# A change to a kernel

A Trainium2 kernel in raw Bass. Each change is traced through the code before it is run; then its result is given, and at the end why.

## The inputs

From the reference program:

~~~python
D_MODEL = 1024
BATCH = 1
SEQ = 256
DEPTH = 2
CHUNK = 64
N_MIXERS = 2
N_LAYERS_A = (DEPTH + 1) // 2
N_LAYERS_B = DEPTH // 2
A_HEADS = 8
A_HEAD_DIM = 64
A_V_DIM = 2 * A_HEAD_DIM
Q_BLOCK = 128
T5_BUCKETS = 32
T5_MAX_DIST = 1024
B_HEADS = 16
B_HEAD_DIM = D_MODEL // B_HEADS
LEFT_CHUNKS = 8
BAND = (LEFT_CHUNKS + 1) * CHUNK
MAX_REL = 256
N_EXPERTS = 16
N_GROUPS = 4
E_PER_GROUP = N_EXPERTS // N_GROUPS
TOPK_GROUPS = 1
TOP_K = 2
D_FF_EXPERT = 512
NORM_EPS = 1e-6
NEG_INF = -1e30
DEPTH_2 = 1
GRID_W = 64
CTX_LEN = 256
HEAD_DIM = 64
EPS = 1e-6
A_WIDTH = D_MODEL // 4
A_HEADS_2 = A_WIDTH // HEAD_DIM
A_CHUNK = 128
B_WIDTH = D_MODEL // 2
B_HEADS_2 = B_WIDTH // HEAD_DIM
B_KV_HEADS = 2
B_GROUP = B_HEADS_2 // B_KV_HEADS
B_KV_WIDTH = B_KV_HEADS * HEAD_DIM
ROPE_AXIS_DIM = HEAD_DIM // 2
ROPE_BASE = 10000.0
C_WIDTH = D_MODEL // 4
C_HEADS = C_WIDTH // HEAD_DIM
C_CHUNK = 64
MIX_WIDTH = A_WIDTH + B_WIDTH + C_WIDTH
OFF_B = 2 * A_WIDTH
OFF_KV = OFF_B + B_WIDTH
def setup_inputs(seed=0):
    out = dict(first_inputs(seed))
    for name, value in second_inputs(seed + 1).items():
        if name != "x":
            out[name + "_2"] = value
    return out
def setup_inputs(seed=0):
    import zlib
    import numpy as np
    out = dict(_drawn_inputs(seed))
    spreads = {}
    factors = {'norm_mix_g': 4.008,
     'a_q_gain': 5.161,
     'a_k_gain': 3.963,
     'a_subln_g': 2.673,
     'b_q_gain': 8.0,
     'b_k_gain': 8.0,
     'b_rel_bias': 4.716,
     'ctx_2': 4.488,
     'b_mod_2': 3.204,
     'norm1_w_2': 8.0,
     'b_s_2': 8.0,
     'q_norm_w_2': 8.0,
     'k_norm_w_2': 8.0,
     'hgrn_norm_w_2': 8.0,
     'norm2_w_2': 4.99,
     'b_grp_2': 7.396,
     'b_exp_2': 45.439}
    for name, (base, spread) in spreads.items():
        noise = np.random.default_rng([zlib.crc32(name.encode()), seed]).standard_normal(out[name].shape)
        drawn = base * np.exp(spread * noise) if base else spread * noise
        out[name] = __import__('jax').numpy.asarray(drawn.astype(out[name].dtype))
    for name, factor in factors.items():
        out[name] = (out[name] * factor).astype(out[name].dtype)
    return out
~~~

## The kernel

This version passes the check below. Parts that the changes do not touch are left out, as marked.

~~~python
from contextlib import ExitStack
import math
import numpy as np
import concourse.bass as bass
from concourse import mybir
F32 = mybir.dt.float32
BF16 = mybir.dt.bfloat16
I32 = mybir.dt.int32
U32 = mybir.dt.uint32
ALU = mybir.AluOpType
ACT = mybir.ActivationFunctionType
AX = mybir.AxisListType
P = 128
D = 1024
KT = D // P
S = 256
# ... lines 17 to 104 left out
def program(nc, x, c, ada_w, ada_b, norm_mix_g, norm_ffn_g, t5_bias, a_w_qkv, a_q_gain, a_k_gain, a_lambda,
# ... lines 106 to 109 left out
    with ExitStack() as ctx:
# ... lines 111 to 114 left out
        ring = [sb(f"ring{s}", [P, KT * CHUNK]) for s in range(NSLOT)]
        xT = sb("xT", [P, KT, S])
        hh = sb("hh", [P, KT, 2 * S])
        sq = sb("sq", [P, KT * S])
        cst, cst2 = sb("cst", [P, N_CST]), sb("cst2", [32, N_CST2])
        vec = sb("vec", [P, N_VEC])
        csil, csil2 = sb("csil", [P, KT, 63]), sb("csil2", [P, KT, 64])
        modrow = sb("modrow", [P, CHUNK])
        mod = sb("mod", [P, 3, N_MOD])
        modc = sb("modc", [P, 2 * KT])
        gain1, affine = sb("gain1", [P, 3, KT]), sb("affine", [P, 3, 2 * KT])
        gain2 = affine[:, :, 0:KT]
        affine_rows = sb("affine_rows", [P, 2, KT])
        gainc = sb("gainc", [P, KT])
        qscale = sb("qscale", [P, 4])
        rt, rstd = sb("rt", [P, S]), sb("rstd", [P, S])
        rw, rb = sb("rw", [P, KT, 16]), sb("rb", [P, 16])
        rw2, rb2 = sb("rw2", [P, KT, 36]), sb("rb2", [P, 36])
        eps, table = sb("eps", [P, 1]), sb("table", [1, 1])
        nlam = sb("nlam", [P, 1])
        lift = sb("lift", [1, 37])
        stat = sb("stat", [P, 4, 12])
        nit = sb("nit", [P, 4], I32)
        arena = sb("arena", [P, 14592])
        def view(at, *shape):
            n = int(np.prod(shape))
            v = arena[:, at:at + n]
            if len(shape) == 2:
                v = v.rearrange("p (a b) -> p a b", a=shape[0])
            elif len(shape) == 3:
                v = v.rearrange("p (a b c) -> p a b c", a=shape[0], b=shape[1])
            elif len(shape) == 4:
                v = v.rearrange("p (a b c d) -> p a b c d", a=shape[0], b=shape[1], c=shape[2])
            return v
        vecrow = view(10240, 2, P)
        t5row = arena[0:8, 10496:11008]
        lamrow = arena[0:1, 11008:11264]
        lamtmp = arena[0:1, 11264:11400]
        bucket = arena[0:32, 11400:11912]
        t5b = arena[0:32, 11912:11920]
        raw = view(0, 16, S)
        v_tok = view(4096, TT, D)
        bias = view(6144, 16, S)
        rt_o, rstd_o = view(8192, S), view(8448, S)
        s_sb = view(10240, 3, 2, P + S)
        probT = [view(12544 + 1024 * n, 2, 2, S) for n in range(2)]
        h_tok = view(0, TT, D)
        x_sel = view(2048, KT, 2 * SLOTS)
        hid, hidT = view(3072, FF), view(3584, FT, 2 * SLOTS)
# ... lines 164 to 169 stand in the diff
        gate_part = arena[:, 5632:6022].bitcast(BF16).rearrange("p (n t e) -> p n t e", n=3, t=TT)
        gate_now = arena[:, 6024:6030].bitcast(BF16).rearrange("p (n t a) -> p n t a", n=3, t=TT)
        gate_col = view(6032, 1)
        ident_part = arena[:, 6040:6104].bitcast(BF16)
        slot_of, gate_of = view(6144, TT, 130), view(6404, TT, 130)
        r0 = 6664
        ctx_tok = view(7300, TT, D)
        ws = view(9348, 4, P)
        bs = arena[0:1, 9860:10372]
        cT = view(10372, KT, S)
        uT, vm = view(0, 2, S), view(512, TT, S)
        q2, k2, vb = view(1024, 4, S), view(2048, 512), view(2560, 4, P)
        dm = view(2048, 4, P)
        bsub, dmT = view(3072, 2, 2, S), view(3072, 2, 4, P)
        mixT = view(4096, 2, S)
        epad, qq = view(4096, 2, 2, S), view(4096, 2, 2, S)
        qh, sc_rows, sc = view(5120, 2, S), view(5120, S), view(5376, 2, P)
        vh, gs = view(5632, 4, S), view(6656, 2, S)
        kd, sq_q = view(7168, 2, 512), view(7168, 4, S)
        o2, sq_k = view(8192, 2, S), view(8192, 512)
        osq, vm_sq, vm_stat = view(8728, 2, S), view(8728, TT, S), view(8704, 24)
        rope_tmp = view(8728, 2, S)
        step, decay = view(9240, 2, 2, NSUB), view(14468, 2, 2, NSUB)
        wsT = view(9348, 4, P)
        z, p2 = view(10372, 2, 2, 2 * S), view(10372, 2, 2, 512)
        key_tok, pT2 = view(12420, 2, 2, 4, P), view(12420, 2, 4, S)
        zrow = modrow[0:1, 0:P]
        shift_cols = modrow[:, 0:KT * 32].rearrange("p (k m) -> p k m", k=KT)
        shift_row = arena[:, 12544:13056]
        rstd_tok = stat[:, 3, 0:TT]
        LK = z
        lnb = sq[:, :].rearrange("p (a b c) -> p a b c", a=2, b=2)
        oT = hh[:, :, S:2 * S]
        ymix = hh[:, :, 0:S]
        by_part = lambda a: a.bitcast(BF16).rearrange("p (n t k c) -> p n t k c", n=a.shape[1] // D, t=TT, c=P)
        halves = ymix.bitcast(BF16).rearrange("p k (n c) -> p n k c", c=P)
        lowest, top, lower = by_part(arena[:, 12420:13444]), by_part(sq[:, 512:1536]), by_part(arena[:, 12544:14592])
        def tok_part(l, n, t):
            if l == 1:
                return lowest[:, 0, t] if n == 2 else halves[:, 2 * n + t]
            return top[:, 0, t] if n == 0 else lower[:, n - 1, t]
        def K(at, n=P, rows=P):
            return cst[0:rows, at:at + n]
        def heads_to(n):
            return K(C_SEL + 30 - 2 * n, 32)
        ident, ones = K(C_ID), K(C_ONE)
        bank = [ctx.enter_context(nc.psum_tensor(f"bank{i}", [P, 512], F32)) for i in range(2)]
        pair = [ctx.enter_context(nc.psum_tensor(f"pair{i}", [P, 2, 512], F32)) for i in range(2)]
        b = [bank[0][:, :], bank[1][:, :], pair[0][:, 0, :], pair[0][:, 1, :], pair[1][:, 0, :], pair[1][:, 1, :]]
        bank6 = ctx.enter_context(nc.psum_tensor("bank6", [P, 512], F32))
        bank7 = ctx.enter_context(nc.psum_tensor("bank7", [P, 512], F32))
# ... lines 221 to 227 left out
        affine_left = view(4640, 2 * KT)
# ... lines 229 to 248 left out
        scores_ps, s_added, max_ready, exp_ready, prob_ready = (sem(n) for n in ("scores_ps", "s_added", "max_ready", "exp_ready", "prob_ready"))
        turn_ps, probT_ready, pv_ps, o_ready = (sem(n) for n in ("turn_ps", "probT_ready", "pv_ps", "o_ready"))
# ... lines 251 to 266 left out
        for l in range(3):
            MOE.append({n: sem(f"{n}_{l}") for n in (
                "pick_ready", "gathered", "sel_a", "sel_b", "gate_ps", "gate_ready", "spread_ps", "up_ps",
                "hid_ready", "hid_turned", "hidT_ready", "down_ps", "y_top", "y_rest", "comb_ps", "added")})
# ... lines 271 to 366 left out
        spare = (view(8324, KT * CHUNK), hh[:, :, :].rearrange("p k n -> p (k n)"))
# ... lines 368 to 375 left out
        def _(sp):
# ... lines 377 to 445 left out
            def experts(l):
# ... lines 447 to 464 left out
                elif l == 2:
# ... lines 466 to 532 left out
            for t in range(TT):
                sp.wait_ge(out_tok, 2 * (t + 1))
                sp.dma_start(out[0, t * P:(t + 1) * P, :], sq[:, t * D:(t + 1) * D]).then_inc(out_done, 16)
            sp.wait_ge(out_done, 16 * TT)
        score2_pair = lambda u: pair[0 if u == 0 else (u - 1) % 2]
        sums, sums_last = (b[7], b[4], b[0], b[1]), (b[7], b[4], b[3], b[2])
        def cols(t):
            return slice(t * P, (t + 1) * P)
# ... lines 541 to 589 left out
        def route_layout(E):
            at, r = r0, {}
            for name, shape in (("score", (TT, 16)), ("sel", (TT, 16)), ("sums", (TT * GROUPS, 6)), ("logits", (TT, 36)),
# ... lines 593 to 596 left out
                r[name] = view(at, *shape)
# ... lines 598 to 609 left out
        def _(pe):
# ... lines 611 to 662 left out
            def idle_products(n, o):
                for _ in range(n):
                    mm(o[:, 0:S], ones, cst[:, C_ID:C_ID + S], start=True, stop=True)
# ... lines 666 to 703 left out
            def attention_layer(l):
# ... lines 705 to 732 left out
                def spread(v, group):
# ... lines 734 to 838 left out
                spread(0, 0)
                project(11, 1)
                spread(1, 0)
# ... lines 842 to 869 left out
                spread(0, 1)
                mods(B[0])
                spread(1, 1)
# ... lines 873 to 912 left out
                idle_products(1, b[7])
# ... lines 914 to 923 left out
            def route(l):
                E = EXPERTS[l]
                n = WIDTH[l]
                idle_products(1, b[7])
# ... lines 928 to 937 left out
                idle_products((4, 5, 3)[l], b[7])
# ... lines 939 to 942 left out
                idle_products(1, b[6])
            def experts(l):
# ... lines 945 to 957 left out
                    last.then_inc(M["gathered"], 1)
                def arrived(j, c, m, first=False, h=0):
                    q = place(l, c, m)
                    if l == 1:
                        pe.wait_ge(M["full"][2 * q + h], 32 * (4 * j + c) + 32)
                    elif h == 0:
                        turns = 3 * j + (3 * c + m) // 4
                        pe.wait_ge(M["full"][q], 32 * turns + (64 if q == 0 and not first else 32))
                def project(j, c, m, first=False):
                    i = 4 * j + c
                    if m == 0:
                        pe.wait_ge(M["sel_a"], i + 1)
                    for k in range(KT):
                        if k % 4 == 0:
                            arrived(j, c, m, first, k // 4)
                        if m == 0 and k == 4:
                            pe.wait_ge(M["sel_b"], i + 1)
                        for a in range(2):
                            last = mm(b[2 + m][half(a), :], x_sel[:, k, half(a)], expert_slot(l, a, c, m)[:, k, :],
                                      start=(k == 0), stop=(k == KT - 1))
                        if k == KT - 1 or (k == 3 and (first or l == 1)):
                            last.then_inc(M["up_ps" if m else "gate_ps"], 1)
                def spread_out(i):
                    pe.wait_ge(M["pick_ready"], 2 * i + 3)
                    for t in range(TT):
                        mm(b[6][:, cols(t)], pick_part[:, t, :], ident_part, start=True, stop=True)
                    for t in range(TT):
                        for n in range(3):
                            for a in range(2):
                                last = mm(b[6][half(a), S:S + 1], pick_part[:, t, half(a)], gate_now[:, n, t, a:a + 1],
                                          start=(n + t == 0), stop=(n == 2 and t == TT - 1))
                    last.then_inc(M["spread_ps"], 1)
                def down(j, c, last_pair):
                    parts = 2 if l == 1 else 1
                    wide = FT // parts
                    for h in range(parts):
                        arrived(j, c, 2, False, h)
                        for n in range(2):
                            if last_pair and h == 0 and n == 1:
                                pe.wait_ge(M["gate_ready"], 3 * (4 * j + c) + 3)
                            for f in range(h * wide, (h + 1) * wide):
                                for a in range(2):
                                    last = mm(b[5 + n][half(a), :], hidT[:, f, half(a)],
                                              expert_slot(l, a, c, 2)[:, f, n * 512:(n + 1) * 512],
                                              start=(f == 0), stop=(f == FT - 1))
                            if h + n >= 1 or parts == 1:
                                last.then_inc(M["down_ps"], 1)
                def combine(i, banks, rs=range(4)):
                    if rs[0] == 0:
# ... lines 1007 to 1014 stand in the diff
                        last.then_inc(M["comb_ps"], 1)
                pe.wait_ge(h_tok_ready, turn(h_tok_ready, 4))
                pe.wait_ge(M["pick_ready"], 1)
                gather_first(0)
                gather_first(1)
                E = EXPERTS[l]
                for t in range(TT):
                    last = mm(b[7][:, 2 * E:3 * E], ones, route_mask(l)[:, t, :], start=(t == 0), stop=(t == TT - 1))
                last.then_inc(rank_ps, 1)
                project(0, 0, 0, True)
                spread_out(0)
                pe.wait_ge(n_ready, l + 1)
                if l == 1:
                    pe.wait_ge(table_in, 64)
                    pe.wait_ge(score_ready, 2)
                    pe.wait_ge(col_ready, AFFINE_ROWS[l])
                    turn_tokens(lambda t, k: ctx_tok[:, t, cols(k)], turned, context_banks)
                m = pe.value_load(nit[0:1, 2:3], min_val=1, max_val=ROUNDS * EXPERTS[l] // 8 - 1)
                def pair_of(j, c, last_pair=False, next_last=False):
                    i = 4 * j + c
                    hid_bank = b[2] if last_pair else b[4]
                    project(j, c, 1)
                    if last_pair:
                        combine(i - 1, sums, (0, 1))
                    else:
                        pe.wait_ge(M["added"], 4 * i + 1)
                    if l == 1 and c == 0:
                        pe.wait_ge(act_step, 4)
                    if not last_pair:
                        pe.wait_ge(M["pick_ready"], 2 * i + 4)
                        pe.wait_ge(parts_ready, TT * l + TT)
                        gather(0)
                    pe.wait_ge(M["hid_ready"], i + 1)
                    for f in range(FT):
                        last = nc.tensor.transpose(hid_bank[:, cols(f)], hid[:, cols(f)], ident)
                    last.then_inc(M["hid_turned"], 1)
                    if last_pair:
                        combine(i - 1, sums, (2, 3))
                    else:
                        pe.wait_ge(M["added"], 4 * i + 2)
                        gather(1)
                    pe.wait_ge(M["hidT_ready"], i + 1)
                    if l == 1 and last_pair:
                        pe.wait_ge(rt_ready, 5)
                    down(j, c, last_pair)
                    if last_pair:
# ... lines 1061 to 1067 stand in the diff
                        spread_out(i + 1)
                with pe.Fori(0, m) as j:
                    for c in range(4):
                        pair_of(j, c)
                for c in range(4):
                    if l == 1 and c == 3:
                        summed_squares(28, b[5])
                    pair_of(m, c, c == 3, c == 2)
                if l == 1:
                    pe.wait_ge(h_ready, turn(h_ready, KT))
                    decay_part(0, S)
                if l == 0:
                    shift_rows(1)
                pe.wait_ge(M["added"], m * 16 + 18)
            def turn_tokens(src, last_sem, banks=b[1:5]):
                for k in range(KT):
                    for t in range(TT):
                        last = nc.tensor.transpose(banks[k // 2][:, cols(k % 2 * TT + t)], src(t, k), ident)
                    if k % 2 == 1:
                        last.then_inc(last_sem, 1)
            def hybrid():
                x0, x1 = b[4], b[5]
                def part(o, n, mms, first=0, last_k=KT):
                    w = chunk_in(in_at + IN_ORDER.index(n))
                    for k in range(first, last_k):
                        lhs, rhs = mms(w, k)
                        last = mm(o, lhs, rhs, start=(k == 0), stop=(k == KT - 1))
                    if last_k == KT:
                        last.then_inc(in_proj, 1)
                def first_part(idx, n, mms):
                    pe.wait_ge(in_ready, idx - 3)
                    part(b[idx % 4][:, 0:S], n, mms)
                def key_in():
                    part(x0, 2, lambda w, k: (w[:, k, 0:P], hh[:, k, :]))
                def query_in(j, first=0, last_k=KT):
                    if first == 0:
                        if j == 0:
                            pe.wait_ge(act_step, 7)
                        else:
                            pe.wait_ge(in_ready, EVAC["k"] + j - 1)
                    part((x1, x0)[j % 2][:, 0:S], 1, lambda w, k: (w[:, k, cols(j)], hh[:, k, 0:S]), first, last_k)
                def value_in(n, t):
                    w = chunk_in(in_at + 2)
                    if t == 0:
                        pe.wait_ge(in_ready, EVAC["q2"] if n == 0 else EVAC["vb0"])
                    for k in range(KT):
                        last = mm(x1[:, cols(t)], hh[:, k, cols(2 * n + t)], w[:, k, P:2 * P], start=(k == 0), stop=(k == KT - 1))
                    if t == 1:
                        last.then_inc(in_proj, 1)
# ... lines 1117 to 1185 left out
                def scores(u):
# ... lines 1187 to 1191 left out
                    elif u == 2:
                        pe.wait_ge(dmT_ready, 4)
                    else:
                        pe.wait_ge(exp_ready, 16 + max(u - 1, 1))
                    for m in range(2):
                        last = mm(score2_pair(u)[:, m, :], q2[half(m), p_, cols(qt)], kd[half(m), p_ // 2, :],
# ... lines 1198 to 1261 left out
                def out_first(n, only=None):
                    if only == 1:
                        pass
                    elif n == 0:
# ... lines 1266 to 1344 left out
                steps(7)
                value_in(0, 1)
                norm_sums()
                pe.wait_ge(state_ready, SUB + 1)
                updates(0, 1)
                updates(1, 0)
                steps(8)
                value_in(1, 0)
                steps(9)
                value_in(1, 1)
                spread_queries(0)
                spread_queries(1)
                steps(10)
                spread_keys()
                mix_value_in(0, 0, 4)
                steps(11)
                mix_value_in(0, 4, KT)
                rotate_queries(0)
                steps(12)
                rotate_queries(1)
                steps(13)
                rotate_keys()
                mix_value_in(1, 0, 4)
                steps(14)
                double_keys(0)
                mix_value_in(1, 4, KT)
                steps(15)
                double_keys(1)
                scores(0)
                pe.wait_ge(act_step, 8)
                pe.wait_ge(in_ready, EVAC["kd0"])
                for t in range(TT):
                    last = nc.tensor.transpose(x0[:, cols(t)], sc_rows[:, cols(t)], ident)
                last.then_inc(sc_ps, 1)
                mix_gate_in(0)
                turn_scores(0)
                mix_gate_in(1)
                turn_scores(1)
                mix()
                scores(1)
                own_values(0)
                transposes(0)
                turn_scores(2)
                turn_scores(3)
                own_values(1)
                transposes(1)
                scores(2)
                scores(3)
                values(0)
# ... lines 1394 to 1401 stand in the diff
                transposes(4)
                scores(6)
                out_first(1)
                transposes(5)
                scores(7)
                values(2)
                out_first(2)
                transposes(6)
                out_first(3, 0)
                transposes(7)
                out_first(3, 1)
                values(3)
                for c in range(KT):
                    out_second(c)
                logits(2, KT - 2)
                logits(2, KT - 1)
                idle_products(1, b[7])
                summed_squares(36)
            pe.wait_ge(x_in, 16 * (2 + len(cond_loads)))
            nc.tensor.transpose(b[0][:, V_C:V_C + 3 * KT], vecrow[V_C:V_C + 3 * KT, 0, :],
                                cst[V_C:V_C + 3 * KT, C_ID + V_C:C_ID + V_C + 3 * KT]).then_inc(vec_ps, 1)
            turn_tokens(lambda t, k: sq[:, t * D + k * P:t * D + (k + 1) * P], turned)
            pe.wait_ge(csil_ready, 1)
            mods(2)
            pe.wait_ge(vec_in, 16 * len(vec_loads))
            nc.tensor.transpose(b[0][:, 0:P], vecrow[:, 0, :], ident)
            rest = N_VEC - P
            nc.tensor.transpose(b[0][:, P:N_VEC], vecrow[0:rest, 1, :], K(C_ID, rest, rest)).then_inc(vec_ps, 1)
            for k in range(4):
                square_sum(k)
            mods_turn(0)
            for k in range(4, KT):
                square_sum(k)
            for k in range(4):
                first_values(0, 0, k)
            mods(3)
            for k in range(2):
                first_values(0, 1, k)
            mods_turn(1)
            for k in range(2, 4):
                first_values(0, 1, k)
            for k in range(4, KT):
                first_values(0, 0, k)
            pe.wait_ge(vec_step, 4)
            mm(b[0][:, 0:1], K(C_ONE, P, 1), lamtmp[:, 132:133], start=True, stop=True).then_inc(vec_ps, 1)
            root_columns(0)
            mods(0)
            mods(1)
# ... lines 1450 to 1475 left out
        def _(act):
# ... lines 1477 to 1488 left out
            def norm_root(src):
                squares(src)
                act.wait_ge(ssq_ps, turn(ssq_ps))
                root(b[4][:, 0:S], rt[:, :], D)
            def context_squares():
                for n in range(4):
                    act.wait_ge(turned, turn(turned))
                    fn(cT[:, 2 * n:2 * n + 2, :], context_banks[n].rearrange("p (k t) -> p k t", k=2), ACT.Copy).then_inc(act_step, 1)
# ... lines 1497 to 1499 left out
            def context_norm():
                act.wait_ge(ssq_ps, turn(ssq_ps))
                root(b[5][:, 0:S], rt[:, :], D)
# ... lines 1503 to 1506 left out
            def norm_attended(l):
# ... lines 1508 to 1511 left out
                root(b[4][:, 0:S], rt[:, :], D)
            def shift_row_copy(l):
                act.wait_ge(row_ps, SHIFT_ROWS[l])
                fn(shift_row, b[5], ACT.Copy).then_inc(row_ready, 1)
            def mods_copy(batch):
                act.wait_ge(mod_rows, MOD_DONE[batch])
                fn(modrow[:, :], b[7], ACT.Copy).then_inc(modrow_ready, 1)
            def attention_layer(l):
                base, heads = 22 * l, 8 * l
                maps = 1 if l == 0 else 2
                def queries(i, h):
                    act.wait_ge(proj_ps, base + i + 1)
                    src = blocks(b[i % 2][:, 0:S])
                    fn(reverse(raw[:, h, :]), src, ACT.Copy)
                    fn(reverse(sq[:, h % 4 * S:(h % 4 + 1) * S]), src, ACT.Square).then_inc(evac, 1)
                def keys(i, h):
                    act.wait_ge(proj_ps, base + i + 1)
                    fn(raw[:, 8 + h, :], b[i % 2][:, 0:S], ACT.Copy)
# ... lines 1530 to 1537 left out
                def value_copy(i, n, t):
                    act.wait_ge(proj_ps, base + i + 1)
                    fn(v_tok[:, t, n * 512:(n + 1) * 512], b[i % 2], ACT.Copy).then_inc(evac, 1)
                def exps(h):
# ... lines 1542 to 1548 left out
                    last.then_inc(exp_ready, 1)
                def turned_copy(h):
# ... lines 1551 to 1554 left out
                    fn(pT[:, 0:2, 0:maps, P:S], b[4][:, 0:2 * maps * P].rearrange("p (k m q) -> p k m q", k=2, m=maps), ACT.Copy)
                    fn(pT[:, 0, 0:maps, 0:P], b[5][:, 0:maps * P].rearrange("p (m q) -> p m q", m=maps),
                       ACT.Copy).then_inc(probT_ready, 1)
                def head_out(h):
                    act.wait_ge(pv_ps, heads + h + 1)
                    last = fn(reverse(oT[:, h, :]), blocks(b[6][:, 0:S]), ACT.Copy)
# ... lines 1561 to 1568 left out
                for i in range(4):
                    queries(2 + i, i)
                    if l == 0 and i == 0:
                        act.wait_ge(vec_ps, 4)
                        fn(t5row, b[5][0:8, :], ACT.Copy).then_inc(t5_row, 1)
# ... lines 1574 to 1601 left out
                value_copy(21, 1, 1)
                exps(4)
                exps(5)
                turned_copy(4)
                exps(6)
                turned_copy(5)
                head_out(4)
                exps(7)
                turned_copy(6)
                head_out(5)
                turned_copy(7)
                head_out(6)
                head_out(7)
                if l == 0:
                    out_root(1)
                mods_copy(2 * l + 4)
            def route(l):
                if l < 2:
                    fn(table[0:1, 0:1], eps[0:1, 0:1], ACT.Sigmoid)
                act.wait_ge(logits_ps, turn(logits_ps))
                act.wait_ge(col_ready, LOGIT_SCALE[l])
                if l < 2:
                    for t in range(TT):
                        last = fn(route_score(l)[:, t, :], b[5 + t][:, 0:16], ACT.Sigmoid, scale=rstd_tok[:, t:t + 1])
                    last.then_inc(score_ready, 1)
                for n in range(4):
                    act.wait_ge(h_turned, turn(h_turned))
                    by_row = h_tok[:, n // 2, :].rearrange("p (k q) -> p q k", k=KT)[:, n % 2 * 64:(n % 2 + 1) * 64, :]
                    fn(by_row, b[n].rearrange("p (q k) -> p q k", k=KT), ACT.Identity,
                       scale=rstd_tok[:, n // 2:n // 2 + 1]).then_inc(h_tok_ready, 1)
                if l == 2:
                    act.wait_ge(gap_ready, 1)
                    fn(route_gap_exp, route_gap, ACT.Exp).then_inc(gap_exp, 1)
                act.wait_ge(h_tok_ready, 4 * l + 4)
                for t in range(TT):
                    fn(tok_part(l, 0, t), by_block(h_tok[:, t, :]), ACT.Copy).then_inc(top_ready, 1)
            def experts(l):
                M = MOE[l]
                def first():
                    for k in range(4):
                        last = fn(x_sel[:, k, :], b[0][:, cols(k)], ACT.Identity, bias=affine_rows[:, 1, k:k + 1],
                                  scale=affine_rows[:, 0, k:k + 1])
                    last.then_inc(M["sel_a"], 1)
                act.wait_ge(col_ready, AFFINE_ROWS[l])
                act.wait_ge(M["gathered"], 1)
                first()
                def gate_out(i):
                    act.wait_ge(M["gate_ps"], 2 * i + 2 if l == 1 else i + 2)
                    fn(gate_act, b[2], ACT.Silu).then_inc(M["gate_ready"], 1)
# ... lines 1651 to 1657 stand in the diff
                    act.wait_ge(M["hid_turned"], i + 1)
                    fn(hidT, (b[2] if last_pair else b[4]).rearrange("p (f s) -> p f s", f=FT),
                       ACT.Copy).then_inc(M["hidT_ready"], 1)
                    if last_pair:
                        act.wait_ge(M["comb_ps"], 4 * i)
                        spread_copy()
                    if not last_pair:
                        act.wait_ge(M["gathered"], 2 * i + 3)
# ... lines 1666 to 1677 stand in the diff
                    context_squares()
                act.wait_ge(n_ready, l + 1)
                m = act.value_load(nit[0:1, 0:1], min_val=1, max_val=ROUNDS * EXPERTS[l] // 2 - 1)
                with act.Fori(0, m) as i:
                    pair_of(i, False)
                if l == 1:
                    context_norm()
                pair_of(m, True)
                act.wait_ge(M["added"], m * 4 + 6)
            def hybrid():
                zz = z.rearrange("p a b t -> p (a b t)")
                def take(dst, src, idx, f=ACT.Copy):
                    act.wait_ge(in_proj, idx + 1)
                    fn(dst, src, f).then_inc(in_ready, 1)
                def decay_in(idx, at):
                    take(z[:, idx % 4 // 2, idx % 2, at:at + S], b[idx % 4][:, 0:S], idx)
                def query(j):
                    act.wait_ge(in_proj, 18 + j)
                    src = b[5 - j % 2][:, 0:S]
                    fn(q2[:, j, :], src, ACT.Copy)
                    fn(sq_q[:, j, :], src, ACT.Square).then_inc(in_ready, 1)
                def keys_doubled(g):
                    act.wait_ge(bc_ps, 47 + g)
                    fn(kd[:, g, :], b[4 + g], ACT.Copy).then_inc(in_ready, 1)
                def decayed(i):
                    for q in (2 * i, 2 * i + 1):
                        act.wait_ge(arg_ready, q + 1)
                        pr = prod_of(q)
                        fn(pr, pr, ACT.Exp).then_inc(prod_exp, 1)
                def exps(u):
                    act.wait_ge(max_ready, 16 + u + 1)
                    for m in range(2):
                        last = fn(p2[:, u % 2, m, :], score2_pair(u)[:, m, :], ACT.Exp, bias=stat[:, u % 4, m:m + 1],
                                  accum_out=stat[:, u % 4, 2 + m:3 + m])
                    last.then_inc(exp_ready, 1)
                def turned_copy(u):
                    act.wait_ge(turn_ps, 16 + u + 1)
                    if u >= 2:
                        act.wait_ge(pv_ps, 16 + u // 2)
                    for m in range(2):
                        last = fn(pT2[:, m, :, cols(u % 2)], b[m].rearrange("p (k q) -> p k q", k=4), ACT.Copy)
                    last.then_inc(probT_ready, 1)
                def heads_out(p_):
                    act.wait_ge(pv_ps, 16 + p_ + 1)
                    fn(ymix[:, 2 + p_, :], b[7][:, 0:S], ACT.Copy).then_inc(o_ready, 1)
                def turned_scores(w):
                    act.wait_ge(dm_ps, w + 1)
                    if w >= 2:
                        act.wait_ge(out_ps, 2)
                    fn(dmT[:, w % 2], b[(5, 4, 4, 5)[w]].rearrange("p (n t) -> p n t", n=4), ACT.Copy).then_inc(dmT_ready, 1)
# ... lines 1728 to 1730 left out
                root(b[4][:, 0:S], rt[:, :], D)
# ... lines 1732 to 1743 left out
                fn(wsT, b[5].rearrange("p (h t) -> p h t", h=4), ACT.Copy).then_inc(act_step, 1)
# ... lines 1745 to 1755 left out
                fn(k2, b[4], ACT.Copy)
                fn(sq_k, b[4], ACT.Square).then_inc(in_ready, 1)
                for n in range(4):
                    act.wait_ge(keys_turned, n + 1)
                    fn(key_tok[:, n // 2, n % 2], b[n].rearrange("p (t k) -> p t k", t=4), ACT.Copy).then_inc(key_tok_ready, 1)
# ... lines 1761 to 1789 left out
                fn(sc_rows, b[7][:, 0:S], ACT.Copy).then_inc(act_step, 1)
# ... lines 1791 to 1793 left out
                for t in range(TT):
                    last = fn(sc.rearrange("p a (h n m i) -> p (a h) n m i", h=2, n=2, m=2)[:, :, t],
                              b[4][:, cols(t)].rearrange("p (a i m) -> p a m i", a=4, m=2), ACT.Copy)
# ... lines 1797 to 1807 left out
                fn(mixT, b[5].rearrange("p (j t) -> p j t", j=2), ACT.Copy).then_inc(act_step, 1)
# ... lines 1809 to 1813 left out
                fn(o2, b[6].rearrange("p (j t) -> p j t", j=2), ACT.Copy).then_inc(act_step, 1)
# ... lines 1815 to 1846 left out
            root(b[4][:, 0:S], rt[:, :], D)
# ... lines 1848 to 1851 left out
            for l in range(2):
# ... lines 1853 to 1856 left out
                if l == 1:
                    act.wait_ge(ssq_ps, turn(ssq_ps))
                    root(b[4][:, 0:S], rt[:, :], D)
# ... lines 1860 to 1868 left out
            for n in range(4):
                act.wait_ge(turned, turn(turned))
                fn(sq[:, n * 512:(n + 1) * 512], b[n], ACT.Copy).then_inc(out_tok, 1)
# ... lines 1872 to 1905 left out
        def _(dve):
# ... lines 1907 to 1930 left out
            def mods_add(batch):
# ... lines 1932 to 1947 left out
                elif batch == 2:
# ... lines 1949 to 1951 left out
                elif batch == 3:
                    add(mod[:, 0, :], 0, 4, 8, slice(0, 8))
                    last = ffns(0)
                elif batch == 4:
                    add(mod[:, 1, :], 1, 0, 8, slice(0, 8))
                    last = mixes(1)
                elif batch == 5:
# ... lines 1959 to 2008 left out
            def attention_layer(l):
# ... lines 2010 to 2044 left out
                def weights(h):
                    dve.wait_ge(exp_ready, heads + h + 1)
# ... lines 2047 to 2214 left out
            def experts(l):
# ... lines 2216 to 2221 left out
                                  affine_rows[:, 1, 4 + k:5 + k], ALU.mult, ALU.add)
                    last.then_inc(M["sel_b"], 1)
                dve.wait_ge(M["gathered"], 2)
                second()
                dve.wait_ge(rank_ps, turn(rank_ps))
                then(nc.vector.tensor_reduce(r["most"], b[7][:, 2 * E:3 * E], AX.X, ALU.max))
                then(ts(r["steps"], K(C_IOTA + 1, ROUNDS - 1), float(SLOTS), None, ALU.mult))
                then(ts(r["steps"], r["steps"], r["most"], None, ALU.is_lt))
                then(nc.vector.tensor_reduce(r["most"], r["steps"], AX.X, ALU.add))
                then(nc.vector.tensor_copy(nit[:, 1:2], r["most"]))
                then(ts(nit[:, 2:3], r["most"], E / 8.0, E / 8.0 - 1.0, ALU.mult, ALU.add))
                then(ts(nit[:, 3:4], r["most"], E / 2.0, E / 2.0 - 2.0, ALU.mult, ALU.add))
                ts(nit[:, 0:1], r["most"], E / 2.0, E / 2.0 - 1.0, ALU.mult, ALU.add).then_inc(n_ready, 1)
                nc.vector.tensor_copy(ident_part, ident)
                nc.vector.tensor_copy(pick_part, pick).then_inc(M["pick_ready"], 1)
                then(nc.vector.tensor_copy(gate_part[:, 0], gate_of))
                then(tt(gate_of, gate_of, gate_part[:, 0], ALU.subtract))
                then(nc.vector.tensor_copy(gate_part[:, 1], gate_of))
                then(tt(gate_part[:, 2], gate_of, gate_part[:, 1], ALU.subtract))
                expert_gate(l, slice(0, 2))
                if l == 0:
                    then(nc.vector.memset(shift_cols, 0.0))
                    nc.vector.tensor_copy(shift_cols[:, :, 0], mod[:, 1, SH1:SH1 + KT]).then_inc(col_ready, 1)
                for t in range(TT):
                    rest = by_block(h_tok[:, t, :])
                    dve.wait_ge(top_ready, TT * l + t + 1)
                    then(tt(rest, rest, tok_part(l, 0, t), ALU.subtract))
                    then(nc.vector.tensor_copy(tok_part(l, 1, t), rest))
                    tt(tok_part(l, 2, t), rest, tok_part(l, 1, t), ALU.subtract).then_inc(parts_ready, 1)
                def added(i, banks):
                    for r in range(4):
                        dve.wait_ge(M["comb_ps"], 4 * i + r + 1)
                        for k in range(2 * r, 2 * r + 2):
                            last = stt(xT[:, k, :], banks[r][:, k % 2 * S:(k % 2 + 1) * S],
                                       mod[:, l, G2 + k:G2 + k + 1], xT[:, k, :], ALU.mult, ALU.add)
                        last.then_inc(M["added"], 1)
                def pair_of(i, last_pair, next_last=False):
                    if not last_pair:
                        nxt = bass.ds(2 * i + 2, 2)
                        dve.wait_ge(M["spread_ps"], i + 1)
                        expert_pick(l, slot_of[:, :, nxt], pick_part)
                        expert_gate(l, nxt)
                    dve.wait_ge(M["gate_ready"], 3 * i + 2)
                    dve.wait_ge(M["up_ps"], 2 * i + 2 if l == 1 else i + 1)
                    by_row = lambda a: a.rearrange("p (q f) -> p q f", f=FT)
                    stt(hid.rearrange("p (f q) -> p q f", f=FT), by_row(gate_act), gate_col, by_row(b[3]),
                        ALU.mult, ALU.mult).then_inc(M["hid_ready"], 1)
                    if last_pair:
                        added(i - 1, sums)
# ... lines 2271 to 2277 stand in the diff
                        dve.wait_ge(M["y_top"], 4 * i + 2 * n + 2)
                        tt(y_part[:, 2, at], y_sel[:, at], y_part[:, 1, at], ALU.subtract).then_inc(M["y_rest"], 1)
                    if not next_last:
                        added(i, sums_last if last_pair else sums)
                dve.wait_ge(n_ready, l + 1)
                m = dve.value_load(nit[0:1, 3:4], min_val=1, max_val=ROUNDS * EXPERTS[l] // 2 - 2)
                with dve.Fori(0, m) as i:
                    pair_of(i, False)
                pair_of(m, False, True)
                m = m + 1
                if l == 1:
                    norm(cT, gainc)
                pair_of(m, True)
                if l == 0:
                    dve.wait_ge(M["added"], m * 4 + 6)
                if l == 1:
                    dve.wait_ge(M["added"], m * 4 + 6)
            def hybrid():
                norm(xT[:, :, :], gain1[:, 2, :])
                route_weights(2)
                nc.vector.memset(zrow, 0.0).then_inc(zero_ready, 1)
                dve.wait_ge(ln_ready, 1)
                dve.wait_ge(in_proj, 8)
                l5 = sq[:, :].rearrange("p (n h t) -> p n h t", n=4, h=2)
                z5 = z.rearrange("p a b (h t) -> p (a b) h t", h=2)
                for h in range(2):
                    then(stt(nlk[:, h].rearrange("p a b t -> p (a b) t"), z5[:, :, h], 0.0, l5[:, :, h], ALU.max, ALU.add))
                z8, l8 = z.rearrange("p a b t -> p (a b t)"), sq[:, :]
                then(stt(z8, z8, 0.0, l8, ALU.min, ALU.subtract))
                one = cst[:, C_ONE:C_ONE + 1].broadcast_to([P, S])
                then(nc.vector.memset(bpad[:, 0, :, 0:1], 0.0))
                then(nc.vector.memset(bpad[:, 1, :, S:S + 1], 0.0))
                then(nc.vector.memset(epad[:, 0, :, S - 1:S], 0.0))
                then(nc.vector.memset(epad[:, 1, :, 0:1], 0.0))
                for hp in range(2):
                    scan = nc.vector.tensor_tensor_scan
                    then(scan(bpad[:, 0, hp, 1:S + 1], one, z[:, 0, hp, 0:S], 0.0, ALU.mult, ALU.add))
                    then(scan(bpad[:, 1, hp, S - 1::-1], one, z[:, 1, hp, S - 1::-1], 0.0, ALU.mult, ALU.add))
                    then(scan(epad[:, 0, hp, S - 2::-1], one[:, 1:S], z[:, 0, hp, 2 * S - 1:S:-1], 0.0, ALU.mult, ALU.add))
                    then(scan(epad[:, 1, hp, 1:S], one[:, 1:S], z[:, 1, hp, S:2 * S - 1], 0.0, ALU.mult, ALU.add))
                for d in range(2):
                    bx = bpad[:, d, :, 1:S + 1] if d == 0 else bpad[:, d, :, 0:S]
                    r0_ = ref_col(d, 0)
                    ref = bpad[:, d, :, r0_:r0_ + 15 * SUB + 1:SUB].unsqueeze(3).broadcast_to([P, 2, NSUB, SUB])
                    sub = lambda a: a.rearrange("p b (j t) -> p b j t", t=SUB)
                    then(tt(sub(bsub[:, d]), sub(bx), ref, ALU.subtract))
                    then(stt(lks[:, d], nlk[:, 0, d], -1.0, bsub[:, d], ALU.mult, ALU.subtract))
                    end = SUB - r0_
                    far = bpad[:, d, :, end:end + 15 * SUB + 1:SUB]
# ... lines 2327 to 2381 left out
                def maxima(u):
                    dve.wait_ge(scores_ps, 16 + u + 1)
                    nc.vector.tensor_reduce(stat[:, u % 4, 0:2], score2_pair(u)[:, :, :], AX.X, ALU.max,
                                            negate=True).then_inc(max_ready, 1)
                def weights(u):
                    dve.wait_ge(exp_ready, 16 + u + 1)
# ... lines 2388 to 2513 left out
_OUTS = [((1, S, D), "float32")]
# ... lines 2515 to 2534 left out
~~~

## The check

Each version is built for the chip and then run in the instruction-level simulator with its race detector on. The run must end, and the outputs must be finite and agree with the reference within bounds. A version can fail by a data race, a semaphore race, a deadlock, NaN or inf, wrong values, a read of memory that it has not written, or a refusal by the build. The simulator fills memory that was never written with NaN and refuses most reads of bytes that still belong to an earlier tile. The race detector takes semaphore waits and drains, with what follows from them, as order. Queue order serves between TensorE's matmuls and transposes, except in the row-tile case below; on another engine it does not order a compute instruction's write after an earlier compute instruction's read, whatever the distance. It also counts as data races, when nothing orders them, two engines on one PSUM bank and 32-partition quadrant, reads included; two matmuls from different row tiles of one tiling mode into one bank and quadrant; and two Pool instructions in which different Q7 cores both read or both write the same 16 partitions, the cores being counted from each operand's start partition. A wait on an engine's compute instruction covers its earlier compute instructions. Most reads of SBUF or PSUM bytes last written under another tensor's name are refused, padding included.

## Change 1, to the kernel above

~~~diff
--- before.py
+++ after.py
@@ -164,6 +164,7 @@
         y_sel = view(4096, D)
         gate_act = y_sel[:, 0:FF]
         y_part = arena[:, 0:3 * D // 2].bitcast(BF16).rearrange("p (n d) -> p n d", n=3)
+        y_whole, spread_whole = view(0, D), view(7700, S)
         pick = view(5120, TT, 2 * SLOTS)
         spread = arena[:, 5376:5504].bitcast(BF16)
         pick_part = arena[:, 5504:5632].bitcast(BF16).rearrange("p (t s) -> p t s", t=TT)
@@ -1007,8 +1008,15 @@
                         pe.wait_ge(M["added"], 4 * i + 2)
                     for r in rs:
                         if r % 2 == 0:
-                            pe.wait_ge(M["y_rest"], 4 * i + 2 + r)
+                            if l == 2:
+                                pe.wait_ge(M["y_top"], 2 * i + 1 + r // 2)
+                            else:
+                                pe.wait_ge(M["y_rest"], 4 * i + 2 + r)
                         for k in range(2):
+                            if l == 2:
+                                last = mm(banks[r][:, k * S:(k + 1) * S], y_whole[:, cols(2 * r + k)], spread_whole,
+                                          start=True, stop=True)
+                                continue
                             for n in range(3):
                                 last = mm(banks[r][:, k * S:(k + 1) * S], y_part[:, n, cols(2 * r + k)], spread,
                                           start=(n == 0), stop=(n == 2))
@@ -1061,7 +1069,9 @@
                         combine(i, sums_last)
                     else:
                         project(j + (c + 1) // 4, (c + 1) % 4, 0)
-                        if next_last:
+                        if next_last and l == 2:
+                            pe.wait_ge(M["y_top"], 2 * i + 2)
+                        elif next_last:
                             pe.wait_ge(M["y_rest"], 4 * i + 3)
                         else:
                             combine(i, sums)
@@ -1394,8 +1404,10 @@
                 out_sums()
                 transposes(2)
                 scores(4)
+                idle_products(10, b[7][:, S:2 * S])
                 transposes(3)
                 out_spread()
+                idle_products(5, b[7][:, S:2 * S])
                 values(1)
                 scores(5)
                 out_first(0)
@@ -1651,7 +1663,7 @@
                     act.wait_ge(M["spread_ps"], i + 1)
                     fn(gate_col, b[6][:, S:S + 1], ACT.Copy).then_inc(M["gate_ready"], 1)
                 def spread_copy():
-                    fn(spread, b[6][:, 0:S], ACT.Copy).then_inc(M["gate_ready"], 1)
+                    fn(spread_whole if l == 2 else spread, b[6][:, 0:S], ACT.Copy).then_inc(M["gate_ready"], 1)
                 def pair_of(i, last_pair):
                     if not last_pair:
                         spread_copy()
@@ -1666,12 +1678,16 @@
                         first()
                     for n in range(2):
                         act.wait_ge(M["down_ps"], 3 * i + 2 + n if l == 1 else 2 * i + 1 + n)
+                        if l == 2:
+                            fn(y_whole[:, n * 512:(n + 1) * 512], b[5 + n], ACT.Copy).then_inc(M["y_top"], 1)
+                            continue
                         fn(y_part[:, 0, n * 512:(n + 1) * 512], b[5 + n], ACT.Copy).then_inc(M["y_top"], 1)
                         act.wait_ge(M["y_rest"], 4 * i + 2 * n + 1)
                         fn(y_part[:, 1, n * 512:(n + 1) * 512], y_sel[:, n * 512:(n + 1) * 512],
                            ACT.Copy).then_inc(M["y_top"], 1)
                     if not last_pair:
-                        act.wait_ge(M["y_rest"], 4 * i + 4)
+                        if l < 2:
+                            act.wait_ge(M["y_rest"], 4 * i + 4)
                         gate_out(i + 1)
                 gate_out(0)
                 if l == 1:
@@ -2271,7 +2287,7 @@
                     else:
                         dve.wait_ge(M["gathered"], 2 * i + 4)
                         second()
-                    for n in range(2):
+                    for n in range(0 if l == 2 else 2):
                         at = slice(n * 512, (n + 1) * 512)
                         dve.wait_ge(M["y_top"], 4 * i + 2 * n + 1)
                         tt(y_sel[:, at], b[5 + n], y_part[:, 0, at], ALU.subtract).then_inc(M["y_rest"], 1)
~~~

### Trace

1. The hunks in order.
   - a) New names: `y_whole` at arena columns 0..1023 and `spread_whole` at 7700..7955, both fp32.
   - b) `combine`, l == 2: waits on `y_top`, with one fp32 product per 256-column half.
   - c) `pair_of` on PE: the `next_last` wait becomes `y_top >= 2i+2`.
   - d) `hybrid`: 10 idle products after `scores(4)` and 5 after `out_spread()`, into bank 7 columns 256..511.
   - e) `spread_copy` writes `spread_whole` for l == 2.
   - f) ACT copies `b[5+n]` straight to `y_whole`, one `y_top` per half, and drops its `y_rest` waits.
   - g) The DVE residual loop becomes `range(0)` for l == 2.

2. Counts of `y_top`. ACT increments twice per pair, so half n of pair i gives 2i+n+1. `combine` waits for `2 * i + 1 + r // 2`. Pair 0 gives 1 at r=0 and 2 at r=2, and pair 5 gives 11 and 12. In the last pair, `combine(i - 1, sums, (0, 1))` waits for 2i-1 and `(2, 3)` for 2i, both reached in pair i-1. `combine(i, sums_last)` then waits for 2i+1 and 2i+2. All waits match. In the printed code `y_rest` has no waiter left for l == 2. The SP loads for l == 2 are left out.

3. Can ACT overwrite `y_whole` while PE still reads it? The write for pair i+1 follows `act.wait_ge(M["down_ps"], 2 * i + 1 + n)` with i raised by one. On PE, `down` of pair i+1 is issued after all of `combine(i)`; in the last pair both partial combines precede `down`. Matmuls complete in program order, so that wait covers the reads. The first write lands on `h_tok`, whose parts DVE has finished reading by `pe.wait_ge(parts_ready, TT * l + TT)`, which comes before pair 0's `down`. `x_sel` starts at 2048, beyond 1023.

4. `spread_whole`: is it written before it is read, and is it free when rewritten? In a non-last pair `spread_copy()` precedes both `y_top` increments on ACT, so the `combine` wait covers it. Its next write follows `gate_out(i+1)`, which waited `spread_ps` at i+2. PE issues that `spread_out` after `combine(i)`. In the pair before the last, the combine is postponed, and `act.wait_ge(M["comb_ps"], 4 * i)` holds the last copy. The columns lie in old `kd`, whose score products belong to the earlier hybrid part. `ctx_tok` belongs to l == 1, and `spare` begins at 8324. The tail of `route_layout(32)` is unseen, though ACT waits `n_ready` before its pair loop.

5. Bank 6 once DVE no longer reads it. ACT reads `b[6]` for half 1 and then raises `y_top` to 2i+2. PE waits for exactly that before `spread_out(i + 1)`, either through `combine` at r=2 or through the `next_last` branch. Bank 5 is covered by the same wait. Down's write over the spread values in bank 6 follows `hidT_ready`, which ACT raises after `spread_copy()`. In the last pair it follows the `gate_ready` wait 3i+3.

6. `gate_act` shares `y_sel`, and the guard `y_rest >= 4i+4` is gone. DVE no longer touches `y_sel` for l == 2. Its remaining read is the `hid` product of pair i. PE turns `hid` after `hid_ready` at i+1, and ACT has waited `hid_turned` at i+1 before `gate_out(i+1)`. `gate_col` has the same cover.

7. Legality and numerics of the new products. Both operands are fp32 in SBUF, K=128, M=128, N=256, into half of one 2 KiB bank. The second half's `start=True` clears bits and leaves the first half's data, and neither half accumulates further. The spread matrix is 0 or 1, so replacing three bf16 parts by fp32 values loses nothing that the three parts kept.

8. Idle products in `hybrid`. Bank 7 has another user: `fn(ymix[:, 2 + p_, :], b[7][:, 0:S], ACT.Copy)`, released by `pv_ps >= 16 + p_ + 1`. For p_=0 it may start once `values(0)` completes. The added products write columns 256..511 of the same bank in all four quadrants. Disjoint columns do not help: the Trainium skill's PSUM page says a TensorE write and a ScalarE read collide on one bank and quadrant even at disjoint columns.

9. Does some PE wait between `values(0)` and the ten products cover `heads_out(0)`? The printed one is in `scores(4)`: `exp_ready >= 16 + 3`, met by `exps(2)`. `exps(2)` needs only `max_ready` 19, which follows `scores(2)`, issued before `values(0)`. So it can finish before the bank 7 copy begins. It covers that copy only if ACT places `heads_out(0)` ahead of `exps(2)`; the ACT order is left out.
   `transposes(2)` needs the weights of turn 2, which follow the same `exps(2)`, and the free banks 0 and 1, which the turned copy of turn 1 gives. `values(0)` already needed that copy. The bodies of `transposes` and `out_sums` are not printed.

10. Does `transposes(3)` help? Reusing banks 0 and 1 would call for turned copy 2, and that copy itself waits `pv_ps >= 17`, the same release as `heads_out(0)`. But `transposes(3)` comes after the ten products, so it cannot order them. Bank 7's proper hand-over is `o_ready`, raised by the copy. `idle_products` has no wait, and the next value product, where that wait would belong, is later still. The five products after `out_spread()` meet the same question with one more possible cover.

11. Could the products also damage data? With `start=True` they clear bank 7's bits. `values(0)` is complete and `values(1)` has not begun, so no printed accumulation is open. Where `out_sums` and `out_spread` write is unseen. The hazard is the bank access, not the sums.

12. Weighing. The fp32 combine path closes on its counts and reuse waits. The weak place is PE writing bank 7 while ACT may still copy head pair 0 from it, with no printed wait between them. The unseen ACT order or a wait in `out_sums` could close it, which keeps a pass open. The forecast is a data race by PSUM bank conflict at the first group of ten idle products.

Verdict before the run: it fails with a data race (chance of passing: 39 in 100).

### Result

The version failed with a data race.

~~~text
PsumBankConflict: PSUM bank conflict (core 0): PE WRITE(bank7) and the earlier Activation READ(bank7) both use PSUM bank 7, partitions 0-31, and nothing orders them: the earlier instruction is Activation instruction #627 and engine PE is only synchronized with Activation instructions through #624.
Prior Instruction I-8963 : ACT Activation wait:S[pv_ps]>=17 out=[dt.float32@hh_set+1024:[[4096, 128], [1, 256]]] in=[dt.float32@bank7_set:[[512, 128], [1, 256]], 0, 1, 0] func=ActivationFunctionType.Copy  update:S[o_ready]++1
Current Instruction I-6462 :  PE Matmult out=[dt.float32@bank7_set+256:[[512, 128], [1, 256]]] in=[dt.float32@cst_set:[[2150, 128], [1, 256]], dt.float32@cst_set+128:[[2150, 128], [1, 128]]] start_tensor_calc=True stop_tensor_calc=True tile_size=(128, 128) tile_position=(0, 0) 
~~~

## Trying a fix

Steps 8 to 10 found this. Activation #627 is `heads_out(0)`, reading columns 0..255 after `pv_ps` 17; PE is synchronized only through #624 when an idle product writes column 256 onward. PE needs the copy's `o_ready` increment before the ten products; likely 17.

~~~diff
--- before.py
+++ after.py
@@ -1405,4 +1405,5 @@
                 transposes(2)
                 scores(4)
+                pe.wait_ge(o_ready, 17)
                 idle_products(10, b[7][:, S:2 * S])
                 transposes(3)
~~~

The wait orders both idle groups after `heads_out(0)`, since the five products follow on the same queue. `heads_out(1)` needs `values(1)`, which comes later still. The copy already ran before the reported product, so waiting for it should not deadlock. The main risk is the count: 17 assumes one `o_ready` increment for each of the sixteen earlier heads, whose end lines are left out. A conflict with an unseen bank 7 user near `out_spread` is less likely. Chance of passing: 83 in 100.

The patched version failed with a data race.

~~~text
PsumBankConflict: PSUM bank conflict (core 0): PE WRITE(bank7) and the earlier Activation READ(bank7) both use PSUM bank 7, partitions 0-31, and nothing orders them: the earlier instruction is Activation instruction #627 and engine PE is only synchronized with Activation instructions through #624. Two engines may not access one 2048-byte PSUM bank within the same 32-partition quadrant at the same time, reads included and whether or not their bytes overlap (here partitions 0-127 on Activation and 0-127 on PE): the bank is one single-ported RAM per partition and the hardware does not arbitrate. On trn2 the NEFF runs to completion and NRT reports TRAINIUM_NC_ERROR_TYPE_PSUM_COLLISION (NRT_EXEC_COMPLETED_WITH_ERR, code 1004), a colliding read can return corrupted data and a colliding Activation or DVE write is mostly dropped; measured for every pairing of a PE write, an Activation read or write and a DVE read or write in one block, clean across quadrants and across banks. Order the two with a semaphore wait, or put them on different banks. (neuron-cc's scheduler fences such pairs, in a p
~~~

### A second try, on top of the first

The first try fell short. The same Activation #627 is reported and PE still stands at #624, although `o_ready` 17 now precedes both idle groups. The end of the message, with the PE instruction, is cut. The wait must have passed on earlier increments, so counting sixteen before `heads_out(0)` was wrong; the lines that would give the base are left out. The fault is unchanged: nothing orders a group's write to bank 7 after the first head pair's copy. A repair by a wait needs a count fixed by printed lines. `dmT_ready` is raised by four `turned_scores` copies, and `scores(2)` waits for 4 before `values(0)`. Let the bank 7 copy raise it to 5, and keep the `o_ready` increment on a later Activation instruction that touches no PSUM, after a wait on that copy.

~~~diff
--- before.py
+++ after.py
@@ -1405,5 +1405,5 @@
                 transposes(2)
                 scores(4)
-                pe.wait_ge(o_ready, 17)
+                pe.wait_ge(dmT_ready, 5)
                 idle_products(10, b[7][:, S:2 * S])
                 transposes(3)
@@ -1737,5 +1737,8 @@
                 def heads_out(p_):
                     act.wait_ge(pv_ps, 16 + p_ + 1)
-                    fn(ymix[:, 2 + p_, :], b[7][:, 0:S], ACT.Copy).then_inc(o_ready, 1)
+                    fn(ymix[:, 2 + p_, :], b[7][:, 0:S], ACT.Copy).then_inc(dmT_ready, 1)
+                    act.wait_ge(dmT_ready, 5 + p_)
+                    first_col = ymix[:, 2 + p_, 0:1]
+                    fn(first_col, first_col, ACT.Copy).then_inc(o_ready, 1)
                 def turned_scores(w):
                     act.wait_ge(dm_ps, w + 1)
~~~

Count 5 can come only from the copy of head pair 0, so PE is held until its bank 7 read ends; `values(1)` and the next copy come later. The single-column copy follows its own wait, rewrites the same value and leaves every `o_ready` count as it was. The risks are a left-out use of `dmT_ready` and another bank 7 reader before the second group; both look less likely than a pass. Chance of passing: 77 in 100.

The patched version passed the check.

The pass confirms that holding PE until the bank 7 copy of head pair 0 ends removes the conflict; the patched version was not run on a chip. The patch cures the fault and keeps both idle groups, but they cannot overlap that copy, and `o_ready` now follows an extra one-column copy and a wait in every `heads_out`. The base of 16 for `o_ready` in the first try was a guess at left-out lines, and the second run contradicted it. That the earlier increments outnumber sixteen is inferred from that run. That nothing left out raises `dmT_ready` also rested on unseen lines; the pass agrees with it.

## Why change 1 failed

The deciding rule is in the message and in the Trainium skill's PSUM page: a TensorE write and a ScalarE read on one bank and quadrant collide even at disjoint columns. Before the change, the printed lines had no bank 7 write at these two places, so the copy had the bank to itself there. An overlap on a chip would raise `PSUM_COLLISION` and could corrupt the copied values (not run).

A wait for a count orders the copy only if the count cannot be reached without it, which is where `o_ready` 17 failed.

The trace in hindsight. Steps 8 and 9 decided it, and both hold. Step 9 left the ACT order open, and steps 9 to 11 rested partly on the unprinted `out_sums`, `transposes` and `out_spread`. The result settles that nothing there orders #627 before the reported product. Step 10 named `o_ready` as the proper hand-over without a count, and the first try shows that the count could not be had from the printed lines. No second fault showed. The fp32 combine path of steps 2 to 7 remains in the patched version, whose pass agrees with those steps.

To carry over. When matmuls are added into a PSUM bank, list every other engine's access to that bank in the 32-partition quadrants that they write. An earlier access needs a PE wait that covers it, with a count that cannot be reached without that access, and a later access must itself be ordered after the matmuls; unused columns of the bank give no protection.
